# A change to a kernel

A Trainium2 kernel in Tile. Each change is traced through the code before it is run; then its result is given, and at the end why.

## The inputs

From the reference program:

~~~python
D_MODEL = 2048
BATCH = 1
SEQ = 256
DEPTH = 2
HEAD_DIM = 128
MIX_WIDTH = D_MODEL
ATTN_HEADS = (MIX_WIDTH // 2) // HEAD_DIM
ATTN_WIDTH = ATTN_HEADS * HEAD_DIM
GMLP_WIDTH = MIX_WIDTH - ATTN_WIDTH
GMLP_GROUPS = 8
GMLP_GROUP_DIM = GMLP_WIDTH // GMLP_GROUPS
CHUNK = 128
DILATED_BRANCHES = ((128, 1), (512, 4), (2048, 16))
ROPE_THETA = 10000.0
D_FF = 4 * D_MODEL
NORM_EPS = 1e-6
LN_EPS = 1e-5
IN_WIDTH = 3 * ATTN_WIDTH + 2 * GMLP_WIDTH
kernel_name = "hybrid_dilated_attn_gmlp_trunk"
_drawn_inputs = setup_inputs
def setup_inputs(seed: int = 0) -> dict:
    key = jax.random.key(seed)
    ks = jax.random.split(key, 13)
    f32 = jnp.float32
    nrm = lambda k, shape, s: jax.random.normal(k, shape, f32) * s
    return {
        "x": nrm(ks[0], (BATCH, SEQ, D_MODEL), 1.0),
        "norm1_g": 1.0 + nrm(ks[1], (DEPTH, D_MODEL), 0.02),
        "w_in": nrm(ks[2], (DEPTH, D_MODEL, IN_WIDTH), D_MODEL ** -0.5),
        "gmlp_ln_g": 1.0 + nrm(ks[3], (DEPTH, GMLP_GROUPS, GMLP_GROUP_DIM), 0.02),
        "gmlp_ln_b": nrm(ks[4], (DEPTH, GMLP_GROUPS, GMLP_GROUP_DIM), 0.02),
        "w_spatial": nrm(ks[5], (DEPTH, GMLP_GROUPS, CHUNK, CHUNK), CHUNK ** -0.5),
        "b_spatial": 1.0 + nrm(ks[6], (DEPTH, GMLP_GROUPS, CHUNK), 0.1),
        "w_out": nrm(ks[7], (DEPTH, MIX_WIDTH, D_MODEL), MIX_WIDTH ** -0.5),
        "norm2_g": 1.0 + nrm(ks[8], (DEPTH, D_MODEL), 0.02),
        "w_up": nrm(ks[9], (DEPTH, D_MODEL, D_FF), D_MODEL ** -0.5),
        "w_down": nrm(ks[10], (DEPTH, D_FF, D_MODEL), D_FF ** -0.5),
        "final_g": 1.0 + nrm(ks[11], (D_MODEL,), 0.02),
    }
def setup_inputs(seed=0):
    import zlib
    import numpy as np
    out = dict(_drawn_inputs(seed))
    spreads = {}
    factors = {'norm1_g': 3.218, 'gmlp_ln_g': 7.991, 'gmlp_ln_b': 8.0, 'final_g': 8.41, 'norm2_g': 8.0}
    for name, (base, spread) in spreads.items():
        noise = np.random.default_rng([zlib.crc32(name.encode()), seed]).standard_normal(out[name].shape)
        drawn = base * np.exp(spread * noise) if base else spread * noise
        out[name] = __import__('jax').numpy.asarray(drawn.astype(out[name].dtype))
    for name, factor in factors.items():
        out[name] = (out[name] * factor).astype(out[name].dtype)
    return out
~~~

## The kernel

This version passes the check below.

~~~python
import math
from contextlib import ExitStack
import concourse.bass as bass
import concourse.tile as tile
from concourse import mybir
from concourse._compat import with_exitstack
F32 = mybir.dt.float32
F32R = mybir.dt.float32r
I32 = mybir.dt.int32
AF = mybir.ActivationFunctionType
OP = mybir.AluOpType
AX = mybir.AxisListType
P = 128
D = 2048
S = 256
DEPTH = 2
KC = D // P
NH = 8
AW = NH * P
INW = 5 * AW
DFF = 4 * D
NORM_EPS = 1e-6
LN_EPS = 1e-5
SCALE = P ** -0.5
GC0 = math.sqrt(2.0 / math.pi)
GC1 = GC0 * 0.044715
MAGIC = float(0x5F3759DF)
BRANCHES = ((128, 1), (512, 4), (2048, 16))
NEG = -1.0e30
RAW_BUFS = 3
SUB_BUFS = 5
AHEAD_DMA = 2
AHEAD_SUB = 3
BUDGET = 1.2
def constants():
    import numpy as np
    half = P // 2
    inv = (10000.0 ** (-np.arange(half, dtype=np.float64) / half)).astype(np.float32)
    ang = (np.arange(S, dtype=np.float32)[:, None] * inv[None, :]).astype(np.float64)
    cos, sin = np.cos(ang).T, np.sin(ang).T
    cos = np.concatenate([cos, cos], 0)
    sin = np.concatenate([-sin, sin], 0)
    d = P + np.arange(P)[:, None] - np.arange(2 * P)[None, :]
    n = np.zeros(d.shape)
    for window, dilation in BRANCHES:
        n += (d >= 0) & (d <= window) & (d % dilation == 0)
    mask = np.where(n > 0, np.log(np.maximum(n, 1)), NEG)
    tri = np.triu(np.ones((P, P)))
    return np.concatenate([cos, sin, mask, tri, np.eye(P)], 1).astype(np.float32)
@with_exitstack
def trunk(ctx: ExitStack, tc: tile.TileContext, xT, consts, gains, w_in, b_sp, w_sp, w_out, w_up, w_down, out):
    nc = tc.nc
    ctx.enter_context(tc.manual_schedule())
    cp = ctx.enter_context(tc.tile_pool(name="cp", bufs=1))
    wp = ctx.enter_context(tc.tile_pool(name="wp", bufs=1))
    tp = ctx.enter_context(tc.tile_pool(name="tp", bufs=1))
    pacc = ctx.enter_context(tc.tile_pool(name="pacc", bufs=4, space=bass.MemoryType.PSUM))
    paux = ctx.enter_context(tc.tile_pool(name="paux", bufs=4, space=bass.MemoryType.PSUM))
    vec, act, pe = nc.vector, nc.scalar, nc.tensor
    def t32(name, shape, bufs=1, tag=None):
        return tp.tile([P, *shape], F32, name=name, tag=tag or name, bufs=bufs)
    def acc_bank():
        return pacc.tile([P, 512], F32, name="acc", tag="acc")
    def aux_bank():
        return paux.tile([P, 512], F32, name="aux", tag="aux")
    class WTile:
        def __init__(self, src, kc, n):
            self.src, self.kc, self.n = src, kc, n
            self.raw = None
            self.hi, self.lo = [None, None], [None, None]
        def load(self):
            self.raw = wp.tile([P, self.kc, self.n], F32, name="raw", tag="raw", bufs=RAW_BUFS)
            h = self.kc // 2
            for i in range(2):
                nc.sync.dma_start(
                    self.raw[:, i * h:(i + 1) * h, :],
                    self.src[i * h * P:(i + 1) * h * P, :].rearrange("(k p) n -> p k n", p=P),
                ) if self.first else None
            if not self.first:
                nc.sync.dma_start(self.raw, self.src.rearrange("(k p) n -> p k n", p=P))
        first = False
        def split(self, i):
            h = self.kc // 2
            r = self.raw[:, i * h:(i + 1) * h, :]
            hi = wp.tile([P, h, self.n], F32R, name="hi", tag="hi", bufs=SUB_BUFS)
            lo = wp.tile([P, h, self.n], F32R, name="lo", tag="lo", bufs=SUB_BUFS)
            act.activation(hi, r, AF.Copy)
            vec.tensor_tensor(lo, r, hi.bitcast(F32), op=OP.subtract)
            self.hi[i], self.lo[i] = hi, lo
    con = cp.tile([P, 1024], F32, name="con")
    cols = cp.tile([P, (2 * DEPTH + 1) * KC + 2 * DEPTH * NH], F32, name="cols")
    g_all = cols[:, 0:(2 * DEPTH + 1) * KC].rearrange("p (a b) -> p a b", b=KC)
    lnb = cols[:, (2 * DEPTH + 1) * KC:].rearrange("p (a b c) -> p a b c", a=DEPTH, b=2)
    cos, sin = con[:, 0:256], con[:, 256:512]
    mask, tri, ident = con[:, 512:768], con[:, 768:896], con[:, 896:1024]
    ones = cp.tile([P, P], F32, name="ones")
    x = cp.tile([P, KC, S], F32, name="x")
    hs = cp.tile([P, KC, 2, S], F32R, name="hs")
    queue = []
    now = [0]
    def later(delay, cost, fn):
        queue.append((now[0] + delay, cost, fn))
    def run_queue(budget):
        while queue and queue[0][0] <= now[0] and budget > 0:
            _, cost, fn = queue.pop(0)
            budget -= cost
            fn()
    def flush():
        while queue:
            _, _, fn = queue.pop(0)
            fn()
    class Norm:
        def __init__(self, g):
            self.g = g
            self.acc = None
        def chunks(self, c, n=2, last=False):
            for j in range(c, c + n):
                if last:
                    vec.tensor_scalar(x[:, j, :], x[:, j, :], g_all[:, self.g, j:j + 1], None, op0=OP.mult)
                    continue
                act.activation(hs[:, j, 0, :], x[:, j, :], AF.Copy, scale=g_all[:, self.g, j:j + 1])
                vec.scalar_tensor_tensor(hs[:, j, 1, :], x[:, j, :], g_all[:, self.g, j:j + 1],
                                         hs[:, j, 0, :].bitcast(F32), op0=OP.mult, op1=OP.subtract)
        def square(self, c):
            if self.acc is None:
                self.acc = t32("nacc", [2, S])
                act.activation(self.acc, x[:, c:c + 2, :], AF.Square)
            else:
                sq = t32("nsq", [2, S])
                act.activation(sq, x[:, c:c + 2, :], AF.Square)
                vec.tensor_tensor(self.acc, self.acc, sq, op=OP.add)
        def factor(self):
            ps = aux_bank()
            for tt in range(2):
                for j in range(2):
                    pe.matmul(ps[:, tt:tt + 1], lhsT=self.acc[:, j, tt * P:(tt + 1) * P], rhs=ones[:, 0:1],
                              start=(tt == 0 and j == 0), stop=(j == 1), skip_group_check=True)
            self.r = t32("nr", [2])
            rsqrt(self.r, ps[:, 0:2], 1.0 / D, NORM_EPS, 2)
            self.diag = t32("ndiag", [2, P])
            for tt in range(2):
                vec.tensor_scalar(self.diag[:, tt, :], ident, self.r[:, tt:tt + 1], None, op0=OP.mult)
        def spread(self):
            self.ps = aux_bank()
            pe.matmul(self.ps[:, 0:S], lhsT=ones, rhs=self.diag.rearrange("p a b -> p (a b)"), start=True, stop=True)
            self.R = t32("nR", [S])
            act.activation(self.R, self.ps[:, 0:S], AF.Copy)
    def rsqrt(y, src, scale, eps, n):
        v = t32("rv", [n], tag=f"rv{n}")
        t = t32("rt", [n], tag=f"rt{n}")
        vec.tensor_scalar(v, src, scale, eps, op0=OP.mult, op1=OP.add)
        vec.tensor_scalar(t.bitcast(I32), v.bitcast(I32), 1, None, op0=OP.logical_shift_right)
        vec.tensor_scalar(y.bitcast(I32), t.bitcast(I32), -1.0, MAGIC, op0=OP.mult, op1=OP.add)
        for _ in range(3):
            vec.tensor_tensor(t, v, y, op=OP.mult)
            vec.tensor_tensor(t, t, y, op=OP.mult)
            vec.tensor_scalar(t, t, -0.5, 1.5, op0=OP.mult, op1=OP.add)
            vec.tensor_tensor(y, y, t, op=OP.mult)
    steps = []
    def transposed(w, rows0, nk, col0, ncols, moving, after):
        for c in range(0, ncols, 256):
            bank = [None]
            nt = nk // 8
            for kt in range(nt):
                wt = WTile(w[rows0 + kt * 8 * P:rows0 + (kt + 1) * 8 * P, col0 + c:col0 + c + 256], 8, 256)
                for i in range(2):
                    def mm(wt=wt, i=i, kt=kt, bank=bank):
                        if kt == 0 and i == 0:
                            bank[0] = acc_bank()
                        ps = bank[0]
                        for cb in range(2):
                            for k in range(4):
                                kk = kt * 8 + i * 4 + k
                                o = ps[:, cb * S:(cb + 1) * S]
                                hi = wt.hi[i][:, k, cb * P:(cb + 1) * P]
                                lo = wt.lo[i][:, k, cb * P:(cb + 1) * P]
                                xh, xl = moving(kk)
                                end = kk == nk - 1
                                pe.matmul(o, lhsT=hi, rhs=xh, start=(kk == 0 and cb == 0), stop=False,
                                          skip_group_check=True)
                                pe.matmul(o, lhsT=hi, rhs=xl, start=False, stop=False, skip_group_check=True)
                                pe.matmul(o, lhsT=lo, rhs=xh, start=False, stop=end, skip_group_check=True)
                    done = kt == nt - 1 and i == 1
                    steps.append((wt, i, mm, (lambda c=c, bank=bank: after(c, bank[0])) if done else None))
    def natural(w, col0, ncols, after):
        for c in range(0, ncols, 512):
            bank = [None, None]
            for kt in range(4):
                wt = WTile(w[kt * 4 * P:(kt + 1) * 4 * P, col0 + c:col0 + c + 512], 4, 512)
                for i in range(2):
                    def mm(wt=wt, i=i, kt=kt, bank=bank):
                        if kt == 0 and i == 0:
                            bank[:] = [acc_bank(), acc_bank()]
                        for k in range(2):
                            kk = kt * 4 + i * 2 + k
                            for tt in range(2):
                                xh = hs[:, kk, 0, tt * P:(tt + 1) * P]
                                xl = hs[:, kk, 1, tt * P:(tt + 1) * P]
                                hi, lo = wt.hi[i][:, k, :], wt.lo[i][:, k, :]
                                pe.matmul(bank[tt], lhsT=xh, rhs=hi, start=(kk == 0), stop=False)
                                pe.matmul(bank[tt], lhsT=xh, rhs=lo, start=False, stop=False)
                                pe.matmul(bank[tt], lhsT=xl, rhs=hi, start=False, stop=(kk == KC - 1))
                    done = kt == 3 and i == 1
                    steps.append((wt, i, mm, (lambda c=c, bank=bank: after(c, bank)) if done else None))
    def mark(fn):
        steps.append((None, 0, fn, None))
    def from_hs(k):
        return hs[:, k, 0, :], hs[:, k, 1, :]
    def from_tiles(tiles, n):
        return lambda k: (tiles[k // n][0][:, k % n, 0, :], tiles[k // n][0][:, k % n, 1, :])
    def new_half(cell):
        cell[0] = tp.tile([P, NH, 2, S], F32R, name="half", tag="half", bufs=2)
    def gelu(z, y, shape):
        u = t32("gu", shape, tag="tmpA", bufs=2)
        act.activation(u, z, AF.Square)
        vec.tensor_scalar(u, u, GC1, GC0, op0=OP.mult, op1=OP.add)
        vec.tensor_tensor(u, u, z, op=OP.mult)
        act.activation(u, u, AF.Tanh)
        vec.tensor_scalar(u, u, 0.5, 0.5, op0=OP.mult, op1=OP.add)
        vec.tensor_tensor(y, u, z, op=OP.mult)
    def update(norm, c, ps, final, last):
        vec.tensor_tensor(x[:, c:c + 2, :], x[:, c:c + 2, :], ps.rearrange("p (a b) -> p a b", a=2), op=OP.add)
        if final:
            if last:
                norm.square(c)
                norm.chunks(c, last=True)
            else:
                norm.chunks(c)
                norm.square(c)
    def layer(l, n1, n2, n3, last):
        par = {}
        def start():
            sb = t32("spb", [NH, P])
            nc.gpsimd.dma_start(sb, bass.AP(tensor=b_sp.tensor, offset=b_sp.offset + l * AW,
                                            ap=[[0, P], [P, NH], [1, P]]))
            ws = tp.tile([P, NH, P], F32, name="wsp", tag="wsp", bufs=1)
            nc.gpsimd.dma_start(ws, w_sp[l])
            par["spb"], par["wsp"] = sb, ws
            nc.gpsimd.tensor_tensor(ws, ws, tri[:, None, :].to_broadcast([P, NH, P]), op=OP.mult)
            par["vt"] = t32("vt", [2, AW])
            par["y"] = t32("gy", [2, AW])
        def shift():
            for i in range(2):
                ps = aux_bank()
                pe.matmul(ps, lhsT=ones, rhs=par["wsp"][:, 4 * i:4 * i + 4, :].rearrange("p a b -> p (a b)"),
                          start=True, stop=True)
                for g in range(4 * i, 4 * i + 4):
                    sb = par["spb"][:, g, :]
                    vec.scalar_tensor_tensor(sb, ps[:, (g - 4 * i) * P:(g - 4 * i + 1) * P], lnb[:, l, 1, g:g + 1], sb,
                                             op0=OP.mult, op1=OP.add)
        mark(start)
        mix_a, mix_g = [None], [None]
        qk = {}
        def after_v(c, bank):
            for tt in range(2):
                act.activation(par["vt"][:, tt, c:c + 512], bank[tt], AF.Copy, scale=n1.r[:, tt:tt + 1])
        def rope():
            n1.factor()
        def rope2():
            n1.spread()
            n1.cos, n1.sin = t32("cosR", [S]), t32("sinR", [S])
            vec.tensor_tensor(n1.cos, cos, n1.ps[:, 0:S], op=OP.mult)
            vec.tensor_tensor(n1.sin, sin, n1.ps[:, 0:S], op=OP.mult)
        def after_qk(name, j, ps):
            v3 = ps.rearrange("p (a b) -> p a b", a=2)
            sw = t32("sw", [2, S], bufs=1, tag="tmpB")
            h = P // 2
            act.activation(sw[0:h], v3[h:P], AF.Copy)
            act.activation(sw[h:P], v3[0:h], AF.Copy)
            o = t32(name, [2, S], bufs=2)
            vec.tensor_tensor(o, v3, n1.cos[:, None, :].to_broadcast([P, 2, S]), op=OP.mult)
            vec.tensor_tensor(sw, sw, n1.sin[:, None, :].to_broadcast([P, 2, S]), op=OP.mult)
            vec.tensor_tensor(o, o, sw, op=OP.add)
            qk[name] = o
            if name == "q":
                q, k = qk["q"], qk["k"]
                later(2, 3.0, lambda: scores(j, q, k))
        def scores(j, q, k):
            s1, s0 = aux_bank(), aux_bank()
            for h in range(2):
                pe.matmul(s1[:, h * S:(h + 1) * S], lhsT=q[:, h, P:S], rhs=k[:, h, :], start=(h == 0), stop=True,
                          skip_group_check=True)
            for h in range(2):
                pe.matmul(s0[:, h * P:(h + 1) * P], lhsT=q[:, h, 0:P], rhs=k[:, h, 0:P], start=(h == 0), stop=True,
                          skip_group_check=True)
            p1, p0 = t32("p1", [2, S], bufs=1), t32("p0", [2, P], bufs=1)
            m = t32("mx", [2, 2])
            den = t32("den", [2, 2])
            for n, (s, p, w) in enumerate(((s1, p1, S), (s0, p0, P))):
                vec.scalar_tensor_tensor(p, s[:, 0:2 * w].rearrange("p (a b) -> p a b", a=2), SCALE,
                                         mask[:, None, 2 * P - w:].to_broadcast([P, 2, w]), op0=OP.mult, op1=OP.add)
                vec.tensor_reduce(m[:, n, :], p, axis=AX.X, op=OP.max, negate=True)
                for h in range(2):
                    act.activation(p[:, h, :], p[:, h, :], AF.Exp, bias=m[:, n, h:h + 1],
                                   accum_out=den[:, n, h:h + 1])
            later(1, 1.5, lambda: normalise(j, p1, p0, den))
        def normalise(j, p1, p0, den):
            vec.reciprocal(den, den)
            for n, p in enumerate((p1, p0)):
                for h in range(2):
                    vec.tensor_scalar(p[:, h, :], p[:, h, :], den[:, n, h:h + 1], None, op0=OP.mult)
            later(1, 0.5, lambda: turn(j, p1, p0))
        def turn(j, p1, p0):
            pts = []
            for h in range(2):
                ps = aux_bank()
                for n, src in enumerate((p0[:, h, :], p1[:, h, 0:P], p1[:, h, P:S])):
                    pe.transpose(ps[:, n * P:(n + 1) * P], src, ident)
                pt = t32("pt", [3 * P], bufs=2)
                act.activation(pt, ps[:, 0:3 * P], AF.Copy)
                pts.append(pt)
            later(1, 1.0, lambda: values(j, pts))
        def values(j, pts):
            ps = aux_bank()
            vt = par["vt"]
            for h in range(2):
                c = (2 * j + h) * P
                pe.matmul(ps[:, h * S:(h + 1) * S], lhsT=vt[:, 0, c:c + P], rhs=pts[h][:, 0:S], start=(h == 0),
                          stop=False, skip_group_check=True)
                pe.matmul(ps[:, h * S + P:(h + 1) * S], lhsT=vt[:, 1, c:c + P], rhs=pts[h][:, S:3 * P], start=False,
                          stop=True, skip_group_check=True)
            if mix_a[0] is None:
                new_half(mix_a)
            to_half(mix_a[0], 2 * j, ps.rearrange("p (a b) -> p a b", a=2))
        def to_half(t, c, src):
            act.activation(t[:, c:c + 2, 0, :], src, AF.Copy)
            vec.tensor_tensor(t[:, c:c + 2, 1, :], src, t[:, c:c + 2, 0, :].bitcast(F32), op=OP.subtract)
        def after_gv(c, bank):
            for tt in range(2):
                z = t32("gz", [512], tag="tmpB", bufs=1)
                act.activation(z, bank[tt], AF.Copy, scale=n1.r[:, tt:tt + 1])
                gelu(z, par["y"][:, tt, c:c + 512], [512])
            later(1, 1.5, lambda c=c: stats(c))
        def stats(c):
            if "mv" not in par:
                par["mv"] = t32("mv", [2, 2 * NH])
            for tt in range(2):
                for g in range(c // P, c // P + 4):
                    st = t32("bst", [6], bufs=2)
                    vec.bn_stats(st, par["y"][:, tt, g * P:(g + 1) * P])
                    mv2 = t32("bmv", [2], bufs=2)
                    vec.bn_aggr(mv2, st)
                    n = tt * NH + g
                    vec.tensor_copy(par["mv"][:, :, n:n + 1], mv2[:, :, None])
            if c:
                later(1, 1.5, layer_norm)
        def layer_norm():
            rs = t32("lrs", [2 * NH])
            rsqrt(rs, par["mv"][:, 1, :], 1.0, LN_EPS, 2 * NH)
            par["rs"] = rs
            for tt in range(2):
                later(0, 1.5, lambda tt=tt: layer_norm2(tt, 0))
                later(0, 1.5, lambda tt=tt: layer_norm2(tt, 1))
            for j in range(4):
                later(1, 0.7, lambda j=j: spatial(j))
        def layer_norm2(tt, half):
            y, rs, mv = par["y"], par["rs"], par["mv"]
            for g in range(half * 4, half * 4 + 4):
                n = tt * NH + g
                yg = y[:, tt, g * P:(g + 1) * P]
                vec.tensor_scalar(yg, yg, mv[:, 0, n:n + 1], rs[:, n:n + 1], op0=OP.subtract, op1=OP.mult)
        def spatial(j):
            ps = aux_bank()
            for h in range(2):
                g = 2 * j + h
                for c in range(2):
                    pe.matmul(ps[:, (2 * h + c) * P:(2 * h + c + 1) * P], lhsT=par["y"][:, c, g * P:(g + 1) * P],
                              rhs=par["wsp"][:, g, :], start=(h == 0 and c == 0), stop=True, skip_group_check=True)
            if "sp" not in par:
                par["sp"] = t32("sp", [NH, S], tag="vt")
            for h in range(2):
                g = 2 * j + h
                vec.scalar_tensor_tensor(par["sp"][:, g, :].rearrange("p (a b) -> p a b", a=2),
                                         ps[:, h * S:(h + 1) * S].rearrange("p (a b) -> p a b", a=2),
                                         lnb[:, l, 0, g:g + 1],
                                         par["spb"][:, g, None, :].to_broadcast([P, 2, P]),
                                         op0=OP.mult, op1=OP.add)
        def after_gu(c, ps):
            z = t32("uz", [2, S], tag="tmpB", bufs=1)
            vec.tensor_tensor(z, ps.rearrange("p (a b) -> p a b", a=2), n1.R[:, None, :].to_broadcast([P, 2, S]),
                              op=OP.mult)
            u = t32("ug", [2, S], tag="ug", bufs=2)
            gelu(z, u, [2, S])
            later(0, 1.5, lambda: gate(c // P, u))
        def gate(g, u):
            vec.tensor_tensor(u, u, par["sp"][:, g:g + 2, :], op=OP.mult)
            if mix_g[0] is None:
                new_half(mix_g)
            to_half(mix_g[0], g, u)
        base = len(steps)
        natural(w_in[l], 2 * AW, AW, after_v)
        hook(base + 1, n1.factor)
        hook(base + 4, rope2)
        hook(base + 6, shift)
        for j in range(4):
            transposed(w_in[l], 0, KC, AW + j * 256, 256, from_hs, lambda c, ps, j=j: after_qk("k", j, ps))
            transposed(w_in[l], 0, KC, j * 256, 256, from_hs, lambda c, ps, j=j: after_qk("q", j, ps))
        natural(w_in[l], 4 * AW, AW, after_gv)
        transposed(w_in[l], 0, KC, 3 * AW, AW, from_hs, after_gu)
        mark(flush)
        both = from_tiles([mix_a, mix_g], NH)
        transposed(w_out[l], 0, KC, 0, D, both, lambda c, ps: update(n2, c // P, ps, True, False))
        hid = [[None] for _ in range(8)]
        def after_up(e):
            def f(c, ps):
                if hid[e][0] is None:
                    new_half(hid[e])
                z = t32("mz", [2, S], tag="tmpA", bufs=2)
                vec.tensor_tensor(z, ps.rearrange("p (a b) -> p a b", a=2), n2.R[:, None, :].to_broadcast([P, 2, S]),
                                  op=OP.mult)
                vec.scalar_tensor_tensor(z, z, 0.0, z, op0=OP.max, op1=OP.mult)
                to_half(hid[e][0], c // P, z)
            return f
        base = len(steps)
        for e in range(9):
            if e < 8:
                transposed(w_up[l], 0, KC, e * 1024, 1024, from_hs, after_up(e))
            if e:
                transposed(w_down[l], (e - 1) * 1024, 8, 0, D, from_tiles([hid[e - 1]], NH),
                           lambda c, ps, e=e: update(n3, c // P, ps, e == 8, last))
        hook(base + 1, n2.factor)
        hook(base + 2, n2.spread)
    hooks = {}
    def hook(i, fn):
        hooks.setdefault(i, []).append(fn)
    norms = [Norm(i) for i in range(2 * DEPTH + 1)]
    for l in range(DEPTH):
        layer(l, norms[2 * l], norms[2 * l + 1], norms[2 * l + 2], l == DEPTH - 1)
    subs = [(wt, i) for wt, i, _, _ in steps if wt is not None]
    tiles = [wt for wt, i in subs if i == 0]
    loaded, split = [0], [0]
    def load_to(n):
        while loaded[0] < min(n, len(tiles)):
            tiles[loaded[0]].load()
            loaded[0] += 1
    def split_to(n):
        while split[0] < min(n, len(subs)):
            wt, i = subs[split[0]]
            wt.split(i)
            split[0] += 1
    tiles[0].first = True
    xv = xT.rearrange("(k p) t -> p k t", p=P)
    nc.scalar.dma_start(cols, gains)
    nc.scalar.dma_start(x[:, 0:2, :], xv[:, 0:2, :])
    load_to(1)
    nc.scalar.dma_start(x[:, 2:4, :], xv[:, 2:4, :])
    for c in range(4, KC, 4):
        nc.scalar.dma_start(x[:, c:c + 4, :], xv[:, c:c + 4, :])
    nc.gpsimd.dma_start(con, consts)
    vec.memset(ones, 1.0)
    norms[0].chunks(0, 2)
    split_to(1)
    norms[0].chunks(2, 2)
    for c in range(4, KC, 2):
        norms[0].chunks(c, 2)
        if c == 6:
            load_to(2)
            split_to(2)
    for c in range(0, KC, 2):
        norms[0].square(c)
    done = 0
    for n, (wt, i, mm, after) in enumerate(steps):
        now[0] = done
        if wt is None:
            mm()
        else:
            load_to((done + 1) // 2 + 1 + AHEAD_DMA)
            split_to(done + 1 + AHEAD_SUB)
            mm()
            done += 1
            if after is not None:
                after()
        for fn in hooks.get(n, []):
            fn()
        run_queue(BUDGET)
    flush()
    n = norms[-1]
    n.factor()
    n.spread()
    ov = out.rearrange("(k p) t -> p k t", p=P)
    for c in range(0, KC, 2):
        vec.tensor_tensor(x[:, c:c + 2, :], x[:, c:c + 2, :], n.R[:, None, :].to_broadcast([P, 2, S]), op=OP.mult)
        if c % 4 == 2:
            nc.sync.dma_start(ov[:, c - 2:c + 2, :], x[:, c - 2:c + 2, :])
def kernel(x, norm1_g, w_in, gmlp_ln_g, gmlp_ln_b, w_spatial, b_spatial, w_out, norm2_g, w_up, w_down, final_g):
    import numpy as np
    import concourse.bacc as bacc
    from concourse.bass_utils import run_bass_kernel_spmd
    a = {k: np.asarray(v) for k, v in locals().items() if k not in ("np", "bacc", "run_bass_kernel_spmd")}
    gains = np.stack([v for l in range(DEPTH) for v in (a["norm1_g"][l], a["norm2_g"][l])] + [a["final_g"]])
    norm = np.stack([a["gmlp_ln_g"], a["gmlp_ln_b"]], 1)
    arrays = {
        "xT": a["x"][0].T,
        "consts": constants(),
        "gains": np.concatenate([gains.reshape(-1, P).T, norm.reshape(-1, P).T], 1),
        "w_in": a["w_in"],
        "b_sp": a["b_spatial"],
        "w_sp": a["w_spatial"].transpose(0, 3, 1, 2),
        "w_out": a["w_out"],
        "w_up": a["w_up"],
        "w_down": a["w_down"],
    }
    arrays = {f"in_{k}": np.ascontiguousarray(v) for k, v in arrays.items()}
    nc = bacc.Bacc("TRN2", target_bir_lowering=False, num_devices=1)
    args = [nc.dram_tensor(k, v.shape, mybir.dt.from_np(v.dtype), kind="ExternalInput").ap() for k, v in arrays.items()]
    args.append(nc.dram_tensor("out", (D, S), F32, kind="ExternalOutput").ap())
    with tile.TileContext(nc) as tc:
        trunk(tc, *args)
    r = run_bass_kernel_spmd(nc, [arrays], core_ids=[0])
    return np.ascontiguousarray(r.results[0]["out"].T)[None]
~~~

## The check

Each version is built for the chip and then run in the instruction-level simulator with its race detector on. The run must end, and the outputs must be finite and agree with the reference within bounds. A version can fail by a data race, a semaphore race, a deadlock, NaN or inf, wrong values, a read of memory that it has not written, or a refusal by the build. The simulator fills memory that was never written with NaN and refuses most reads of bytes that still belong to an earlier tile. Tile gives a tile its slot at its first write; tiles of one tag take their slots in the order in which the code first writes them, while other ready work may be reordered; a deadlock over slots is found when the kernel is built.

## Change 1, to the kernel above

~~~diff
--- before.py
+++ after.py
@@ -54,13 +54,13 @@
     cp = ctx.enter_context(tc.tile_pool(name="cp", bufs=1))
     wp = ctx.enter_context(tc.tile_pool(name="wp", bufs=1))
     tp = ctx.enter_context(tc.tile_pool(name="tp", bufs=1))
-    pacc = ctx.enter_context(tc.tile_pool(name="pacc", bufs=4, space=bass.MemoryType.PSUM))
+    pacc = ctx.enter_context(tc.tile_pool(name="pacc", bufs=2, space=bass.MemoryType.PSUM))
     paux = ctx.enter_context(tc.tile_pool(name="paux", bufs=4, space=bass.MemoryType.PSUM))
     vec, act, pe = nc.vector, nc.scalar, nc.tensor
     def t32(name, shape, bufs=1, tag=None):
         return tp.tile([P, *shape], F32, name=name, tag=tag or name, bufs=bufs)
-    def acc_bank():
-        return pacc.tile([P, 512], F32, name="acc", tag="acc")
+    def acc_banks():
+        return pacc.tile([P, 2, 512], F32, name="acc", tag="acc")
     def aux_bank():
         return paux.tile([P, 512], F32, name="aux", tag="aux")
     class WTile:
@@ -107,42 +107,42 @@
             fn()
     def flush():
         while queue:
-            _, _, fn = queue.pop(0)
-            fn()
+            queue.pop(0)[2]()
     class Norm:
         def __init__(self, g):
             self.g = g
-            self.acc = None
-        def chunks(self, c, n=2, last=False):
+            self.acc = []
+        def chunks(self, c, n=2):
             for j in range(c, c + n):
-                if last:
-                    vec.tensor_scalar(x[:, j, :], x[:, j, :], g_all[:, self.g, j:j + 1], None, op0=OP.mult)
-                    continue
                 act.activation(hs[:, j, 0, :], x[:, j, :], AF.Copy, scale=g_all[:, self.g, j:j + 1])
                 vec.scalar_tensor_tensor(hs[:, j, 1, :], x[:, j, :], g_all[:, self.g, j:j + 1],
                                          hs[:, j, 0, :].bitcast(F32), op0=OP.mult, op1=OP.subtract)
-        def square(self, c):
-            if self.acc is None:
-                self.acc = t32("nacc", [2, S])
-                act.activation(self.acc, x[:, c:c + 2, :], AF.Square)
+        def square(self, c, alone=False):
+            sq = t32("nsq", [2, S], tag="cross", bufs=2) if self.acc else t32("nacc", [2, S])
+            act.activation(sq, x[:, c:c + 2, :], AF.Square)
+            if not self.acc or alone:
+                self.acc.append(sq)
             else:
-                sq = t32("nsq", [2, S])
-                act.activation(sq, x[:, c:c + 2, :], AF.Square)
-                vec.tensor_tensor(self.acc, self.acc, sq, op=OP.add)
+                vec.tensor_tensor(self.acc[0], self.acc[0], sq, op=OP.add)
         def factor(self):
             ps = aux_bank()
             for tt in range(2):
-                for j in range(2):
-                    pe.matmul(ps[:, tt:tt + 1], lhsT=self.acc[:, j, tt * P:(tt + 1) * P], rhs=ones[:, 0:1],
-                              start=(tt == 0 and j == 0), stop=(j == 1), skip_group_check=True)
+                n = 0
+                for a in self.acc:
+                    for j in range(2):
+                        n += 1
+                        pe.matmul(ps[:, tt:tt + 1], lhsT=a[:, j, tt * P:(tt + 1) * P], rhs=ones[:, 0:1],
+                                  start=(tt == 0 and n == 1), stop=(n == 2 * len(self.acc)), skip_group_check=True)
             self.r = t32("nr", [2])
             rsqrt(self.r, ps[:, 0:2], 1.0 / D, NORM_EPS, 2)
             self.diag = t32("ndiag", [2, P])
             for tt in range(2):
                 vec.tensor_scalar(self.diag[:, tt, :], ident, self.r[:, tt:tt + 1], None, op0=OP.mult)
-        def spread(self):
+        def spread(self, copy=True):
             self.ps = aux_bank()
             pe.matmul(self.ps[:, 0:S], lhsT=ones, rhs=self.diag.rearrange("p a b -> p (a b)"), start=True, stop=True)
+            if not copy:
+                return
             self.R = t32("nR", [S])
             act.activation(self.R, self.ps[:, 0:S], AF.Copy)
     def rsqrt(y, src, scale, eps, n):
@@ -152,81 +152,85 @@
         vec.tensor_scalar(t.bitcast(I32), v.bitcast(I32), 1, None, op0=OP.logical_shift_right)
         vec.tensor_scalar(y.bitcast(I32), t.bitcast(I32), -1.0, MAGIC, op0=OP.mult, op1=OP.add)
         for _ in range(3):
-            vec.tensor_tensor(t, v, y, op=OP.mult)
-            vec.tensor_tensor(t, t, y, op=OP.mult)
-            vec.tensor_scalar(t, t, -0.5, 1.5, op0=OP.mult, op1=OP.add)
-            vec.tensor_tensor(y, y, t, op=OP.mult)
+            vec.scalar_tensor_tensor(t, y, -0.5, y, op0=OP.mult, op1=OP.mult)
+            vec.tensor_tensor(t, t, v, op=OP.mult)
+            vec.scalar_tensor_tensor(y, t, 1.5, y, op0=OP.add, op1=OP.mult)
     steps = []
-    def transposed(w, rows0, nk, col0, ncols, moving, after):
-        for c in range(0, ncols, 256):
-            bank = [None]
-            nt = nk // 8
-            for kt in range(nt):
-                wt = WTile(w[rows0 + kt * 8 * P:rows0 + (kt + 1) * 8 * P, col0 + c:col0 + c + 256], 8, 256)
-                for i in range(2):
-                    def mm(wt=wt, i=i, kt=kt, bank=bank):
-                        if kt == 0 and i == 0:
-                            bank[0] = acc_bank()
-                        ps = bank[0]
-                        for cb in range(2):
-                            for k in range(4):
-                                kk = kt * 8 + i * 4 + k
-                                o = ps[:, cb * S:(cb + 1) * S]
-                                hi = wt.hi[i][:, k, cb * P:(cb + 1) * P]
-                                lo = wt.lo[i][:, k, cb * P:(cb + 1) * P]
-                                xh, xl = moving(kk)
-                                end = kk == nk - 1
-                                pe.matmul(o, lhsT=hi, rhs=xh, start=(kk == 0 and cb == 0), stop=False,
-                                          skip_group_check=True)
-                                pe.matmul(o, lhsT=hi, rhs=xl, start=False, stop=False, skip_group_check=True)
-                                pe.matmul(o, lhsT=lo, rhs=xh, start=False, stop=end, skip_group_check=True)
-                    done = kt == nt - 1 and i == 1
-                    steps.append((wt, i, mm, (lambda c=c, bank=bank: after(c, bank[0])) if done else None))
+    def transposed(w, rows0, nk, col0, ncols, moving, after, pairs=0):
+        nt = nk // 8
+        order = [(c, kt) for c in range(0, ncols, 256) for kt in range(nt)]
+        for n in range(pairs):
+            order[4 * n + 1], order[4 * n + 2] = order[4 * n + 2], order[4 * n + 1]
+        accs = {}
+        for c, kt in order:
+            wt = WTile(w[rows0 + kt * 8 * P:rows0 + (kt + 1) * 8 * P, col0 + c:col0 + c + 256], 8, 256)
+            for i in range(2):
+                def mm(wt=wt, i=i, kt=kt, c=c):
+                    if kt == 0 and i == 0:
+                        accs[c] = acc_banks()
+                    for cb in range(2):
+                        ps = accs[c][:, cb, :]
+                        for k in range(4):
+                            kk = kt * 8 + i * 4 + k
+                            xs = moving(kk)
+                            pe.matmul(ps, lhsT=wt.hi[i][:, k, cb * P:(cb + 1) * P], rhs=xs.rearrange("p a b -> p (a b)"),
+                                      start=(kk == 0), stop=False, skip_group_check=True)
+                            pe.matmul(ps[:, S:], lhsT=wt.lo[i][:, k, cb * P:(cb + 1) * P], rhs=xs[:, 0, :],
+                                      start=False, stop=(kk == nk - 1), skip_group_check=True)
+                done = kt == nt - 1 and i == 1
+                steps.append((wt, i, mm, (lambda c=c: after(c, accs[c])) if done else None))
     def natural(w, col0, ncols, after):
         for c in range(0, ncols, 512):
-            bank = [None, None]
+            acc = [None]
             for kt in range(4):
                 wt = WTile(w[kt * 4 * P:(kt + 1) * 4 * P, col0 + c:col0 + c + 512], 4, 512)
                 for i in range(2):
-                    def mm(wt=wt, i=i, kt=kt, bank=bank):
+                    def mm(wt=wt, i=i, kt=kt, acc=acc):
                         if kt == 0 and i == 0:
-                            bank[:] = [acc_bank(), acc_bank()]
+                            acc[0] = acc_banks()
                         for k in range(2):
                             kk = kt * 4 + i * 2 + k
                             for tt in range(2):
                                 xh = hs[:, kk, 0, tt * P:(tt + 1) * P]
                                 xl = hs[:, kk, 1, tt * P:(tt + 1) * P]
                                 hi, lo = wt.hi[i][:, k, :], wt.lo[i][:, k, :]
-                                pe.matmul(bank[tt], lhsT=xh, rhs=hi, start=(kk == 0), stop=False)
-                                pe.matmul(bank[tt], lhsT=xh, rhs=lo, start=False, stop=False)
-                                pe.matmul(bank[tt], lhsT=xl, rhs=hi, start=False, stop=(kk == KC - 1))
+                                ps = acc[0][:, tt, :]
+                                pe.matmul(ps, lhsT=xh, rhs=hi, start=(kk == 0), stop=False)
+                                pe.matmul(ps, lhsT=xh, rhs=lo, start=False, stop=False)
+                                pe.matmul(ps, lhsT=xl, rhs=hi, start=False, stop=(kk == KC - 1))
                     done = kt == 3 and i == 1
-                    steps.append((wt, i, mm, (lambda c=c, bank=bank: after(c, bank)) if done else None))
+                    steps.append((wt, i, mm, (lambda c=c, acc=acc: after(c, acc[0])) if done else None))
     def mark(fn):
         steps.append((None, 0, fn, None))
     def from_hs(k):
-        return hs[:, k, 0, :], hs[:, k, 1, :]
+        return hs[:, k, :, :]
     def from_tiles(tiles, n):
-        return lambda k: (tiles[k // n][0][:, k % n, 0, :], tiles[k // n][0][:, k % n, 1, :])
+        return lambda k: tiles[k // n][0][:, k % n, :, :]
     def new_half(cell):
         cell[0] = tp.tile([P, NH, 2, S], F32R, name="half", tag="half", bufs=2)
-    def gelu(z, y, shape):
-        u = t32("gu", shape, tag="tmpA", bufs=2)
+    def gelu(z, u, then):
         act.activation(u, z, AF.Square)
-        vec.tensor_scalar(u, u, GC1, GC0, op0=OP.mult, op1=OP.add)
-        vec.tensor_tensor(u, u, z, op=OP.mult)
-        act.activation(u, u, AF.Tanh)
-        vec.tensor_scalar(u, u, 0.5, 0.5, op0=OP.mult, op1=OP.add)
-        vec.tensor_tensor(y, u, z, op=OP.mult)
+        def inner():
+            vec.scalar_tensor_tensor(u, u, GC0 / (4 * GC1), z, op0=OP.add, op1=OP.mult)
+            act.activation(u, u, AF.Tanh, scale=8 * GC1)
+            later(0, 1.0, outer)
+        def outer():
+            then(u, z)
+        later(0, 1.0, inner)
+    def joined(z, ps, scale=1.0):
+        cross = t32("cross", [2, S], bufs=2)
+        act.activation(cross, ps[:, :, S:], AF.Copy, scale=scale)
+        if scale == 1.0:
+            vec.tensor_tensor(z, cross, ps[:, :, 0:S], op=OP.add)
+        else:
+            vec.scalar_tensor_tensor(z, ps[:, :, 0:S], scale, cross, op0=OP.mult, op1=OP.add)
     def update(norm, c, ps, final, last):
-        vec.tensor_tensor(x[:, c:c + 2, :], x[:, c:c + 2, :], ps.rearrange("p (a b) -> p a b", a=2), op=OP.add)
+        vec.tensor_tensor(x[:, c:c + 2, :], x[:, c:c + 2, :], ps[:, :, 0:S], op=OP.add)
+        vec.tensor_tensor(x[:, c:c + 2, :], x[:, c:c + 2, :], ps[:, :, S:], op=OP.add)
         if final:
-            if last:
-                norm.square(c)
-                norm.chunks(c, last=True)
-            else:
+            if not last:
                 norm.chunks(c)
-                norm.square(c)
+            norm.square(c, last and c == KC - 2)
     def layer(l, n1, n2, n3, last):
         par = {}
         def start():
@@ -251,24 +255,24 @@
         mark(start)
         mix_a, mix_g = [None], [None]
         qk = {}
-        def after_v(c, bank):
+        def after_v(c, ps):
             for tt in range(2):
-                act.activation(par["vt"][:, tt, c:c + 512], bank[tt], AF.Copy, scale=n1.r[:, tt:tt + 1])
+                act.activation(par["vt"][:, tt, c:c + 512], ps[:, tt, :], AF.Copy, scale=n1.r[:, tt:tt + 1])
         def rope():
-            n1.factor()
-        def rope2():
             n1.spread()
             n1.cos, n1.sin = t32("cosR", [S]), t32("sinR", [S])
             vec.tensor_tensor(n1.cos, cos, n1.ps[:, 0:S], op=OP.mult)
             vec.tensor_tensor(n1.sin, sin, n1.ps[:, 0:S], op=OP.mult)
+            n1.half = t32("nhalf", [2])
+            vec.tensor_scalar(n1.half, n1.r, 0.5, None, op0=OP.mult)
         def after_qk(name, j, ps):
-            v3 = ps.rearrange("p (a b) -> p a b", a=2)
-            sw = t32("sw", [2, S], bufs=1, tag="tmpB")
+            o = t32(name, [2, S], bufs=2)
+            joined(o, ps)
+            sw = t32("sw", [2, S], bufs=1, tag="tmpA")
             h = P // 2
-            act.activation(sw[0:h], v3[h:P], AF.Copy)
-            act.activation(sw[h:P], v3[0:h], AF.Copy)
-            o = t32(name, [2, S], bufs=2)
-            vec.tensor_tensor(o, v3, n1.cos[:, None, :].to_broadcast([P, 2, S]), op=OP.mult)
+            act.activation(sw[0:h], o[h:P], AF.Copy)
+            act.activation(sw[h:P], o[0:h], AF.Copy)
+            vec.tensor_tensor(o, o, n1.cos[:, None, :].to_broadcast([P, 2, S]), op=OP.mult)
             vec.tensor_tensor(sw, sw, n1.sin[:, None, :].to_broadcast([P, 2, S]), op=OP.mult)
             vec.tensor_tensor(o, o, sw, op=OP.add)
             qk[name] = o
@@ -325,12 +329,14 @@
         def to_half(t, c, src):
             act.activation(t[:, c:c + 2, 0, :], src, AF.Copy)
             vec.tensor_tensor(t[:, c:c + 2, 1, :], src, t[:, c:c + 2, 0, :].bitcast(F32), op=OP.subtract)
-        def after_gv(c, bank):
+        def after_gv(c, ps):
+            z, u = t32("gz", [2, 512], tag="tmpB"), t32("gu", [2, 512], tag="tmpA")
             for tt in range(2):
-                z = t32("gz", [512], tag="tmpB", bufs=1)
-                act.activation(z, bank[tt], AF.Copy, scale=n1.r[:, tt:tt + 1])
-                gelu(z, par["y"][:, tt, c:c + 512], [512])
-            later(1, 1.5, lambda c=c: stats(c))
+                act.activation(z[:, tt, :], ps[:, tt, :], AF.Copy, scale=n1.half[:, tt:tt + 1])
+            def then(u, z):
+                vec.scalar_tensor_tensor(par["y"][:, :, c:c + 512], u, 1.0, z, op0=OP.add, op1=OP.mult)
+                later(1, 1.5, lambda: stats(c))
+            gelu(z, u, then)
         def stats(c):
             if "mv" not in par:
                 par["mv"] = t32("mv", [2, 2 * NH])
@@ -376,12 +382,13 @@
                                          par["spb"][:, g, None, :].to_broadcast([P, 2, P]),
                                          op0=OP.mult, op1=OP.add)
         def after_gu(c, ps):
-            z = t32("uz", [2, S], tag="tmpB", bufs=1)
-            vec.tensor_tensor(z, ps.rearrange("p (a b) -> p a b", a=2), n1.R[:, None, :].to_broadcast([P, 2, S]),
-                              op=OP.mult)
-            u = t32("ug", [2, S], tag="ug", bufs=2)
-            gelu(z, u, [2, S])
-            later(0, 1.5, lambda: gate(c // P, u))
+            z, u = t32("uz", [2, S], tag="tmpB"), t32("ug", [2, S], tag="tmpA")
+            joined(z, ps, 0.5)
+            vec.tensor_tensor(z, z, n1.R[:, None, :].to_broadcast([P, 2, S]), op=OP.mult)
+            def then(u, z):
+                vec.scalar_tensor_tensor(u, u, 1.0, z, op0=OP.add, op1=OP.mult)
+                later(0, 1.5, lambda: gate(c // P, u))
+            gelu(z, u, then)
         def gate(g, u):
             vec.tensor_tensor(u, u, par["sp"][:, g:g + 2, :], op=OP.mult)
             if mix_g[0] is None:
@@ -389,25 +396,28 @@
             to_half(mix_g[0], g, u)
         base = len(steps)
         natural(w_in[l], 2 * AW, AW, after_v)
-        hook(base + 1, n1.factor)
-        hook(base + 4, rope2)
-        hook(base + 6, shift)
+        if l == 0:
+            for i in range(KC // 4):
+                hook(base + 2 + i, lambda i=i: (n1.square(4 * i), n1.square(4 * i + 2)))
+        hook(base + 6, n1.factor)
+        hook(base + 8, rope)
+        hook(base + 10, shift)
         for j in range(4):
             transposed(w_in[l], 0, KC, AW + j * 256, 256, from_hs, lambda c, ps, j=j: after_qk("k", j, ps))
             transposed(w_in[l], 0, KC, j * 256, 256, from_hs, lambda c, ps, j=j: after_qk("q", j, ps))
         natural(w_in[l], 4 * AW, AW, after_gv)
         transposed(w_in[l], 0, KC, 3 * AW, AW, from_hs, after_gu)
+        both = from_tiles([mix_a, mix_g], NH)
         mark(flush)
-        both = from_tiles([mix_a, mix_g], NH)
-        transposed(w_out[l], 0, KC, 0, D, both, lambda c, ps: update(n2, c // P, ps, True, False))
+        transposed(w_out[l], 0, KC, 0, D, both, lambda c, ps: update(n2, c // P, ps, True, False), pairs=1)
         hid = [[None] for _ in range(8)]
         def after_up(e):
             def f(c, ps):
                 if hid[e][0] is None:
                     new_half(hid[e])
-                z = t32("mz", [2, S], tag="tmpA", bufs=2)
-                vec.tensor_tensor(z, ps.rearrange("p (a b) -> p a b", a=2), n2.R[:, None, :].to_broadcast([P, 2, S]),
-                                  op=OP.mult)
+                z = t32("mz", [2, S], tag="tmpA")
+                joined(z, ps)
+                vec.tensor_tensor(z, z, n2.R[:, None, :].to_broadcast([P, 2, S]), op=OP.mult)
                 vec.scalar_tensor_tensor(z, z, 0.0, z, op0=OP.max, op1=OP.mult)
                 to_half(hid[e][0], c // P, z)
             return f
@@ -440,24 +450,22 @@
             split[0] += 1
     tiles[0].first = True
     xv = xT.rearrange("(k p) t -> p k t", p=P)
+    def load_x(c, n):
+        nc.sync.dma_start(x[:, c:c + n, :], xv[:, c:c + n, :])
     nc.scalar.dma_start(cols, gains)
-    nc.scalar.dma_start(x[:, 0:2, :], xv[:, 0:2, :])
+    load_x(0, 2)
     load_to(1)
-    nc.scalar.dma_start(x[:, 2:4, :], xv[:, 2:4, :])
-    for c in range(4, KC, 4):
-        nc.scalar.dma_start(x[:, c:c + 4, :], xv[:, c:c + 4, :])
+    load_x(2, 2)
+    load_x(4, 4)
+    load_to(2)
+    load_x(8, 4)
+    load_to(3)
+    load_x(12, 4)
     nc.gpsimd.dma_start(con, consts)
     vec.memset(ones, 1.0)
-    norms[0].chunks(0, 2)
-    split_to(1)
-    norms[0].chunks(2, 2)
-    for c in range(4, KC, 2):
+    for c in range(0, KC, 2):
         norms[0].chunks(c, 2)
-        if c == 6:
-            load_to(2)
-            split_to(2)
-    for c in range(0, KC, 2):
-        norms[0].square(c)
+        split_to(c // 2 + 1 if c < 10 else 0)
     done = 0
     for n, (wt, i, mm, after) in enumerate(steps):
         now[0] = done
@@ -476,12 +484,12 @@
     flush()
     n = norms[-1]
     n.factor()
-    n.spread()
+    n.spread(copy=False)
     ov = out.rearrange("(k p) t -> p k t", p=P)
-    for c in range(0, KC, 2):
-        vec.tensor_tensor(x[:, c:c + 2, :], x[:, c:c + 2, :], n.R[:, None, :].to_broadcast([P, 2, S]), op=OP.mult)
-        if c % 4 == 2:
-            nc.sync.dma_start(ov[:, c - 2:c + 2, :], x[:, c - 2:c + 2, :])
+    for c in range(KC):
+        vec.scalar_tensor_tensor(x[:, c, :], x[:, c, :], g_all[:, n.g, c:c + 1], n.ps[:, 0:S], op0=OP.mult, op1=OP.mult)
+        if c % 2:
+            nc.sync.dma_start(ov[:, c - 1:c + 1, :], x[:, c - 1:c + 1, :])
 def kernel(x, norm1_g, w_in, gmlp_ln_g, gmlp_ln_b, w_spatial, b_spatial, w_out, norm2_g, w_up, w_down, final_g):
     import numpy as np
     import concourse.bacc as bacc
~~~

### Trace

1. Hunks in order.
- `pacc` goes from 4 slots of one bank to 2 slots of `[P, 2, 512]`.
- `flush` is rewritten.
- `Norm.acc` becomes a list, and the squares take tag `cross` (2 slots).
- `factor` sums over that list. `spread` gains `copy=False`.
- `rsqrt` uses three instructions per iteration.
- `transposed` multiplies hi weights by both halves of `xs` in one 512-column matmul, with lo going into columns `S:`. `pairs` swaps tile order.
- `natural` uses one two-bank tile.
- `gelu` is cut into `inner` and `outer`, both queued by `later`.
- `joined` is new.
- `sw`, `gu`, `ug` and `mz` share tag `tmpA`; `gz` and `uz` share `tmpB`. Each tag has one slot.
- `after_v`, `after_qk`, `after_gv`, `after_gu` and `after_up` follow these changes.
- The hooks move, and the layer 0 squares become hooks.
- The prologue loads and splits are reordered.
- The tail multiplies gain and R in one instruction.

2. PSUM. `pacc` takes 2 × 2 banks and `paux` takes 4, which is 8, the number the Trainium skill gives on its PSUM page. Each matmul output is `accs[c][:, cb, :]`, 512 fp32, one bank. `start=(kk == 0)` on the hi matmul covers all 512 columns of that bank, and lo then adds to `ps[:, S:]`. The next `cb` is a different bank, so clearing its bits leaves the first alone. Columns 0:S hold hi·xh; columns S: hold hi·xl + lo·xh. Both `joined` and `update` add the two. Closed.

3. `pairs=1` makes the order (0,0), (256,0), (0,1), (256,1). Two accumulators are live on two slots. The third, at c=512, comes after `update` for c=0 has been written. Closed.

4. SBUF, in bytes per partition.
- `cp`: 4096+448+512+16384+32768 = 54208.
- `wp`: 24576+20480+20480 = 65536.
- `tp`, large: `half` 32768, `spb` 4096, `wsp` 4096, `vt` 8192, `gy` 8192, `nacc` 2048, `cross` 4096, `ndiag`/`nR`/`cosR`/`sinR` 4096, `q`+`k` 8192, `p1`+`p0` 3072, `pt` 3072, `tmpA` 4096, `tmpB` 4096. That is 90112.
- Small tiles, padded to 32 bytes: about 640.
- Total 210496, against about 208 KiB on the SBUF page of the Trainium skill. It fits by a little over 2 KiB.

5. Arithmetic. With z halved, `(u + GC0/(4*GC1))*z*8*GC1` is 8·GC1·z³ + 2·GC0·z, the old tanh argument; `(tanh+1)*z` is the old result. `rsqrt` computes y(1.5 − 0.5·v·y²). The final gain is applied once, after its block's squares are taken, as before. No value changes beyond rounding.

6. First reads. Layer 0 squares run at base+2 to base+5, `factor` at base+6, and `after_v` reads `n1.r` first at base+7. `rope` at base+8 writes `n1.half` and `n1.cos` long before `after_qk`. The prologue loads three raw tiles and splits five halves, matching 3 and 5 slots. Operands: `joined`, the tail and `shift` each take one PSUM tensor input on VectorE. The last `alone` square stays in `cross` until `factor`, and no later `cross` tile is written. Closed.

7. Slots of the split `gelu`. Before, `gelu` finished at once and `ug` had two slots. Now `z` and `u` must live until `outer` (`u` until `gate`), while `t32` defaults to `bufs=1`. Question: can the next `uz`/`ug` be written before the queued work on the old pair is emitted? Let n be the value of `now` at the last q step (j=3).
- n+2 scores, n+3 normalise, n+4 turn, n+5 values; the queue is then empty.
- n+8: `after_gv(0)`. `inner` costs 1.0, leaving 0.2, so `outer` runs in the same call. n+9: `stats(0)`.
- n+16: `after_gv(512)`, again `inner` and `outer` together. n+17: `stats(512)` queues `layer_norm` for n+18.
The gv pairs therefore close.

8. The gu steps begin at n+17, four per column block.
- n+18: `layer_norm` (1.5) queues four `layer_norm2` and four `spatial`.
- n+19: first `layer_norm2`, budget spent.
- n+20: `after_gu(0)` writes `uz0` and `ug0` and appends `inner0` behind three `layer_norm2` and four `spatial`; the second `layer_norm2` then runs.
- n+21, n+22: third and fourth `layer_norm2`.
- n+23: `spatial(0)` and `spatial(1)` (0.7 each).
- n+24: `after_gu(256)` runs before `run_queue`. The queue holds `spatial(2)`, `spatial(3)`, `inner0`.
So `uz1` and `ug1` are first written in the code while `inner0`, `outer0` and `gate(0)` have not been emitted.

9. Consequence on one slot. `joined(z, ps, 0.5)` first writes `uz1` on VectorE, which needs `uz0`'s `tmpB` slot. That slot is released after all accessors of `uz0`, including `inner0`'s `scalar_tensor_tensor(u, u, ..., z)` on VectorE. That instruction is emitted only at n+25, behind the waiting write on the same engine. ScalarE has the same shape: `Square` into `ug1` wants `tmpA`, held by `ug0` until `Tanh` and `gate(0)`, which are later still. In written order this is a cycle: the write waits on the release, and the release waits on an instruction behind the write.

10. Could reordering break it? `inner0` is independent of `uz1`, so a scheduler free to hoist VectorE work could emit it first. The kernel enters `tc.manual_schedule()` and places each piece with `later` and `run_queue`, so the written order is apparently what the engines get. The definition of `manual_schedule` is not printed; that leaves some doubt.

11. Later blocks. n+25 runs `inner0` then `inner1`, n+26 both `outer`s, n+27 `gate(0)`, n+28 `gate(128-column group 2)`. `after_gu(512)` at n+28 also writes its pair before that second gate is emitted, since `after()` precedes `run_queue`: `ug2` wants the slot of `ug1`, still to be read by its `gate`. This is a second crossing of the same kind. `mz` in `after_up` and `sw` in `after_qk` finish within their callbacks and close.

12. Weighing. PSUM, space, arithmetic and first reads hold. The one-slot `tmpA`/`tmpB` tags, with `gelu` deferred behind layer-norm and spatial work, make the second gu block wait for instructions written after it. This is fixed by the queue arithmetic, not by timing, and would be found when the kernel is built. The forecast is a deadlock over slots, with the remaining doubt on how strictly the written order is kept.

Verdict before the run: it deadlocks (chance of passing: 10 in 100).

### Result

The version deadlocked.

~~~text
DeadlockException: Deadlock detected!
Tile spb_8939 (needed by I-8940, InstDMACopy from kernel.py::238) is waiting for a slot of tag 'spb' (without tag= or offset=, a tile's tag is its name) of pool 'tp' (bufs=1); all of that tag's slots are held by spb_144.
Tile uz_2012 (needed by I-2016, InstTensorScalarPtr from kernel.py::226) is waiting for a slot of tag 'tmpB' of pool 'tp' (bufs=1); all of that tag's slots are held by uz_1893.
Tile raw_2106 (needed by I-2107, InstDMACopy from kernel.py::80) is waiting for a slot of tag 'raw' (without tag= or offset=, a tile's tag is its name) of pool 'wp' (bufs=3); all of that tag's slots are held by raw_1929, raw_1990, raw_2058.
If the tiles on a line above must be live at the same time, raise bufs= for their tag or give some of them another tag.
  line 515, in kernel: with tile.TileContext(nc) as tc:
~~~

## Trying a fix

Steps 8 and 9 found this. `uz_2012`, needed by I-2016 at line 226, likely in `joined`, wants the one `tmpB` slot of `uz_1893`, whose `inner0` and `outer0` are still queued. The repair emits that work, and `gate(0)` for `tmpA`, before the next pair.

~~~diff
--- before.py
+++ after.py
@@ -383,4 +383,6 @@
                                          op0=OP.mult, op1=OP.add)
         def after_gu(c, ps):
+            if c:
+                flush()
             z, u = t32("uz", [2, S], tag="tmpB"), t32("ug", [2, S], tag="tmpA")
             joined(z, ps, 0.5)
~~~

At n+24 the flush emits `spatial(2)`, `spatial(3)`, `inner0`, `outer0` and `gate(0)` in queue order, so both slots can be released before `uz1` and `ug1`. The block at column 0 needs none: the gv pair ends at n+16. Later blocks find their predecessors emitted, which also covers step 11. No space is added. The remaining risk is a later slot or value fault that the deadlock hid; the recount of the other tags found none. Chance of passing: 86 in 100.

The patched version passed the check.

The run confirms that the patched version builds and agrees in the simulator; it was not run on a chip. The patch cures the fault: at column 256 the old pair's readers are written before the new pair. It gives up the budgeted spacing of `inner0`, `outer0` and `gate(0)`, which the budget would have put at n+25, n+26 and n+27 and which now all come at n+24. `spatial(2)` and `spatial(3)` fit the budget of n+24 either way; they only move ahead of the second block's first writes. The calls at columns 512 and 768 find the queue empty, so they add no order.

## Why change 1 failed

A slot is freed once all accessors of its tile are done. With `manual_schedule`, when the old tile holds the tag's only slot, a first write placed ahead of a remaining access to the old tile on the same engine waits for an instruction that cannot start before it. The first half is the stated slot rule with the message; the second is borne out by the run. Before the change `gelu` emitted everything at once, and only `gate` was queued, with two slots for `ug`.

On a chip. The build stops while the instructions are being ordered, so no program exists and nothing reaches a chip.

The trace in hindsight. Steps 7 to 9 decided it, and their queue count to n+24 holds on recount. Step 10 left open how strictly `tc.manual_schedule()` keeps the written order; the result settles that reordering did not break this cycle. The second crossing in step 11, at n+28, was not shown by a message of its own. In the patched version it does not arise: the second block's `inner` and `outer` run at n+24 and its `gate` at n+25, before `after_gu(512)`.

To carry over. When a callback's work is split into queued pieces, count with the real delays, costs and budget how many tiles of a tag are still in use when the next callback first writes that tag. If all the slots are held, no access that must free one may stand behind that write in the kept order, directly or through other waits; emitting all those accesses first is one way to be sure.
